# A change to a kernel

A Trainium2 kernel in raw Bass. Each change is traced through the code before it is run; then its result is given, and at the end why.

## The inputs

From the reference program:

~~~python
D_MODEL = 1024
BATCH = 1
SEQ = 512
DEPTH = 1
RET_HEADS = 4
RET_DK = 128
RET_DV = 256
RET_CHUNK = 128
ROPE_BASE = 10000.0
ATT_PATTERNS = ((128, 1), (512, 4), (2048, 16))
ATT_GROUPS = 3
ATT_HEADS_PER_GROUP = 4
ATT_HEADS = ATT_GROUPS * ATT_HEADS_PER_GROUP
ATT_DH = 128
ATT_QBLOCK = 128
REL_BUCKETS = 32
REL_MAX_EXACT = REL_BUCKETS // 2
REL_MAX_DIST = 2048
N_EXPERTS = 32
TOP_K = 4
D_EXPERT = D_MODEL
SWIGLU_LIMIT = 7.0
SWIGLU_ALPHA = 1.702
MOE_BLOCK = 128
EPS = 1e-6
GN_EPS = 1e-5
RET_QK_W = RET_HEADS * RET_DK
RET_V_W = RET_HEADS * RET_DV
ATT_W = ATT_HEADS * ATT_DH
ATT_OUT_W = ATT_HEADS_PER_GROUP * ATT_DH
IN_SPLITS = (RET_QK_W, RET_QK_W, RET_V_W, RET_V_W, ATT_W, ATT_W, ATT_W, D_MODEL, D_MODEL)
IN_W = 9728
MIX_WIDTH = D_MODEL
DA_HEADS = 4
DA_QK_DIM = 64
DA_V_DIM = 2 * DA_QK_DIM
DA_WIDTH = DA_HEADS * DA_V_DIM
GLA_HEADS = 4
GLA_V_DIM = 64
GLA_K_DIM = GLA_V_DIM // 2
GLA_WIDTH = GLA_HEADS * GLA_V_DIM
GLA_GATE_RANK = 16
GLA_GATE_NORM = 16.0
def setup_inputs(seed=0):
    out = dict(first_inputs(seed))
    for name, value in second_inputs(seed + 1).items():
        if name != "x":
            out[name + "_2"] = value
    for name, value in third_inputs(seed + 2).items():
        if name != "x":
            out[name + "_3"] = value
    return out
def setup_inputs(seed=0):
    import zlib
    import numpy as np
    out = dict(_drawn_inputs(seed))
    spreads = {}
    factors = {'b_mlp1': 5.074,
     'b_mlp2': 5.02,
     'rwkv_k_k_3': 6.966,
     'rwkv_ln_w_3': 8.0,
     'rwkv_ln_b_3': 8.0,
     'norm_final_3': 2.692}
    for name, (base, spread) in spreads.items():
        noise = np.random.default_rng([zlib.crc32(name.encode()), seed]).standard_normal(out[name].shape)
        drawn = base * np.exp(spread * noise) if base else spread * noise
        out[name] = jnp.asarray(drawn.astype(out[name].dtype))
    for name, factor in factors.items():
        out[name] = (out[name] * factor).astype(out[name].dtype)
    return out
~~~

## The kernel

This version passes the check below. Parts that the changes do not touch are left out, as marked.

~~~python
import math
from contextlib import ExitStack
from dataclasses import dataclass
from typing import Callable
import numpy as np
import concourse.bass as bass
from concourse import mybir
F32 = mybir.dt.float32
F32R = mybir.dt.float32r
I32 = mybir.dt.int32
ALU = mybir.AluOpType
ACT = mybir.ActivationFunctionType
AX = mybir.AxisListType.X
P = 128
D = 1024
S = 512
NT = S // P
# ... lines 18 to 30 left out
SPLIT = ("ret", "gate_a", "ret_o", "att", "gate_b", "w_o", "b2_qkv", "b2_rest", "b2_out", "b2_up", "b2_down",
# ... lines 32 to 37 left out
        first, _ = self.span.get(stage, (n, n))
# ... lines 39 to 43 left out
def columns(w, *spans):
    width = sum(n for _, n in spans)
    parts, at = [], 0
# ... lines 47 to 54 left out
class Kit:
    def __init__(self, nc, ctx, A, out, stream):
        self.nc, self.ctx, self.A, self.out, self.stream, self.scoped = nc, ctx, A, out, stream, []
# ... lines 58 to 60 left out
        self.ident = self.sb(ctx, "identity", [P, P])
        self.ones = self.sb(ctx, "ones", [P, P])
        self.ps = ctx.enter_context(nc.psum_tensor("psum", [P, 8, 512], F32))
        self.landed = [self.sem(f"slot{i}_landed") for i in range(RING)]
        self.w = self.sb(ctx, "split_w", [P, 2, 2, HALF], F32R)
        self.rounded, self.split, self.first_used = self.sem("rounded"), self.sem("split"), self.sem("first_used")
        split = [n for n, stage in enumerate(stream.stages) if stage in SPLIT]
# ... lines 68 to 81 left out
    def sb(self, ctx, name, shape, dt=F32):
        return ctx.enter_context(self.nc.sbuf_tensor(name, shape, dt))
    def gap(self, ctx, name, nbytes, side="left"):
        ctx.enter_context(self.nc.sbuf_tensor(f"{name}_gap", [P, nbytes // 4], F32, side=side))
    def sem(self, name):
        sem = self.ctx.enter_context(self.nc.semaphore(name))
        self.scoped.append(sem)
        return sem
# ... lines 90 to 104 left out
    def load(self, eng, dst, src, **kw):
        eng.dma_start(dst, src, **kw).then_inc(self.loads, 16)
        self.loads_n += 16
# ... lines 108 to 114 left out
    def act_root_table(self, scratch):
        self.act_link(self.nc.scalar.activation(scratch[:, 0:1], self.ones[:, 0:1], ACT.Sqrt))
    def dve_link(self, ins):
        self.dve_order_n += 1
        ins.then_inc(self.dve_order, 1)
        self.nc.vector.wait_ge(self.dve_order, self.dve_order_n)
    def slot(self, n, width=512):
        return self.ring[:, n % RING, :].rearrange("p (k n) -> p k n", n=width)
    def issue(self, sp, n):
        for width, at, cols, src in self.stream.chunks[n]:
            nk = src.shape[1]
            dst = self.ring[:, n % RING, 0:nk * width].rearrange("p (k n) -> p k n", n=width)
            sp.dma_start(dst[:, :, at:at + cols], src).then_inc(self.landed[n % RING], 16)
    def refill(self, sp, first, last):
        for n in range(first, last):
# ... lines 130 to 135 stand in the diff
        w = self.slot(n, width)
        for k in range(nk):
            ins = self.nc.tensor.matmul(out, w[:, k, tile * P:tile * P + m], src[:, k, sub], start=(k == 0),
                                        stop=(k == nk - 1))
# ... lines 140 to 142 left out
def linear(K, stage, kind, src, per_unit, act=None, dve=None, act_runs_ahead=2):
# ... lines 144 to 208 left out
class SplitAhead:
    def __init__(self, K, n):
        self.K, self.nc = K, K.nc
# ... lines 212 to 226 left out
        r0, nr, _ = self.halves_of(n)[place]
# ... lines 228 to 230 left out
        raw, high, _ = self.views(n, place)
# ... lines 232 to 234 left out
    def make_low(self, po, n, place):
        raw, high, low = self.views(n, place)
        po.wait_ge(self.K.rounded, self.number(n, place))
        self.nc.gpsimd.tensor_tensor(low, raw, high.bitcast(F32), ALU.subtract).then_inc(self.K.split, 1)
# ... lines 239 to 244 left out
class Onward(SplitAhead):
# ... lines 246 to 256 left out
    def products(self, pe):
        K, nc = self.K, self.nc
        n, lowered = self.first, self.norm.lowered
        _, nr, _ = self.halves_of(n)[0]
        pe.wait_ge(K.split, self.number(n, 0))
# ... lines 262 to 277 left out
class SourceAhead(SplitAhead):
# ... lines 279 to 293 left out
    def low(self, ve, i):
        ve.wait_ge(self.a_high, i + 1)
        part = self.part_of(i)
        self.nc.vector.tensor_tensor(part[:, 1, :, :], self.src[:, 2 * i:2 * i + 2, :], part[:, 0, :, :].bitcast(F32),
                                     ALU.subtract).then_inc(self.a_split, 1)
    def products(self, pe):
        K, n, x = self.K, self.first, self.part_of(0)
        pe.wait_ge(K.split, self.number(n, 0))
# ... lines 302 to 309 left out
class SplitWeights(SplitAhead):
    def __init__(self, K, stage, last=None):
# ... lines 312 to 332 left out
    def ready(self, pe, n, place):
        pe.wait_ge(self.K.split, self.number(n, place))
# ... lines 335 to 345 left out
    def tiles(self, pe, n, pair, out, count=2):
# ... lines 347 to 382 left out
def linear_split(K, stage, kind, src, per_unit, act=None, dve=None, act_runs_ahead=2, paired=True, tiles=None,
                 after=None, guests=(), lead=None, parts=None, hold=False, loads=None, onward=None,
# ... lines 385 to 397 left out
    with ExitStack() as ctx:
        W = SplitWeights(K, stage)
        rows_of = {}
        for j in range(units):
            at = 0
# ... lines 403 to 541 left out
        def scalar(sc, follow=None):
# ... lines 543 to 555 left out
        def vector(ve, follow=None):
# ... lines 557 to 597 left out
class Columns:
    def __init__(self, K, name, vectors, ctx, cols=None):
        self.K, self.vectors, self.at, r = K, vectors, {}, 0
# ... lines 601 to 607 left out
        self.loaded, self.turned, self.copied = (K.sem(f"{name}_{s}") for s in ("loaded", "turned", "copied"))
    def sp(self, sp):
        for key, v in self.vectors:
            n, at = v.shape[0] // P, self.at[key]
            sp.dma_start(self.raw[at:at + n, :], v.rearrange("(k p) -> k p", p=P)).then_inc(self.loaded, 16)
    def pe(self, pe, bank):
        K, r = self.K, self.n
# ... lines 615 to 620 left out
    def __init__(self, K, name, ctx, scale, shift, dst=None, pair=None, xn=None, junk=None):
        self.K, self.nc, self.scale, self.shift, self.dst, self.pair = K, K.nc, scale, shift, dst, pair
# ... lines 623 to 625 left out
        self.inverted, self.normed, self.turned, self.high = (n_(s) for s in ("inverted", "normed", "turned", "high"))
# ... lines 627 to 631 left out
        self.sd = K.sb(ctx, f"{name}_sd", [P, NT])
# ... lines 633 to 705 left out
class Modulation:
    def __init__(self, K, stage, ctx, c_cols, bias_cols, bias, gates, mods, gains, vector, sections, chunk, part_banks,
                 total_banks):
        self.K, self.nc, self.c, self.bias_cols, self.bias = K, K.nc, c_cols, bias_cols, bias
# ... lines 710 to 721 left out
    def part(self, i):
# ... lines 723 to 733 left out
        K, nc = self.K, self.nc
# ... lines 735 to 747 left out
        K, ahead = self.K, len(self.part_banks)
# ... lines 749 to 770 left out
    def dve_section(self, ve, i):
        K, nc, out, s = self.K, self.nc, self.total(i), self.sections[i]
        sec, half = s // 2, s % 2
        ve.wait_ge(self.summed, i + 1)
        if sec in (2, 5):
            ve.wait_ge(self.loaded, 16 * self.gate_loads)
            gate = self.gates[:, sec // 3, half * 512:(half + 1) * 512]
# ... lines 778 to 855 left out
        self.K, self.nc, self.gain = K, K.nc, gain
# ... lines 857 to 862 left out
        self.sd = K.sb(ctx, f"{name}_sd", [P, NT])
# ... lines 864 to 909 left out
        sums, sd, r = (K.sb(ctx, f"turnover_{s}", [P, 2, NT]) for s in ("sums", "sd", "r"))
# ... lines 911 to 986 left out
def add_residual(K, stage, src, per_unit, gate=None, norm=None, final=None, guests=(), lead=None, parts=None, loads=None,
                 onward=None, source=None):
    nc = K.nc
    tiles, after = K.sem(f"{stage}_tiles"), norm or final
    gated = K.sem(f"{stage}_gated")
# ... lines 992 to 1004 left out
RH, RDK, RDV = 4, 128, 256
# ... lines 1006 to 1043 left out
    nc, A = K.nc, K.A
    first, _ = K.stream.span["ret"]
# ... lines 1046 to 1054 left out
        raw, qk, t1 = K.hT[:, 0:2, :], K.hT[:, 2:4, :], K.hT[:, 4:6, :]
        y = K.hT[:, 6:8, :].rearrange("p a (t n) -> p (a t) n", n=RDV)
        W = SplitWeights(K, "ret")
# ... lines 1058 to 1063 left out
        sd = K.sb(ctx, "ret_sdv", [P, NT])
        bias = BiasTables(K, name, ctx, rel, hot, jobs, AG * AH, 2,
                          [K.hT[:, a:a + 3, :].rearrange("p a n -> p (a n)") for a in (5, 2)])
        ps = K.ps
# ... lines 1068 to 1220 left out
        self.K, self.nc, self.rel, self.hot_dram, self.jobs, self.heads = K, K.nc, rel, hot_dram, jobs, heads
# ... lines 1222 to 1239 left out
        for i, (head, q0, w, _, _, _) in enumerate(self.jobs):
# ... lines 1241 to 1243 left out
        for i, (_, _, w, step, base, table) in enumerate(self.jobs):
# ... lines 1245 to 1262 left out
        self.K, self.nc, n_ = K, K.nc, lambda s: K.sem(f"b2_lam_{s}")
# ... lines 1264 to 1270 left out
        A = self.K.A
# ... lines 1272 to 1278 left out
        K, nc, gq, lv = self.K, self.nc, self.gq, self.lv
# ... lines 1280 to 1288 left out
        K, nc = self.K, self.nc
# ... lines 1290 to 1294 left out
    first, _ = K.stream.span["att"]
# ... lines 1296 to 1300 left out
    ps = K.ps
    with ExitStack() as ctx:
        qk = K.hT[:, 0:6, :]
        W = SplitWeights(K, "att", last)
# ... lines 1305 to 1478 left out
class RouteTables:
    def __init__(self, K, ctx, leave, A, gates):
        right = lambda name, shape, dt=F32: ctx.enter_context(K.nc.sbuf_tensor(f"rt_{name}", shape, dt, side="right"))
        self.K, self.A, self.gates = K, A, gates
        self.w, self.b, self.tri = right("w", [P, KD, EXPERTS]), right("b", [P, EXPERTS]), right("tri", [P, P])
# ... lines 1484 to 1491 left out
        K, A = self.K, self.A
# ... lines 1493 to 1517 left out
        K, nc, raw, slots = self.K, self.K.nc, self.b1_raw, self.slots
# ... lines 1519 to 1535 left out
def route(K, R, mix):
    nc = K.nc
    A = K.A
    logit_done, masked, placed = K.sem("rt_logits"), K.sem("rt_masked"), K.sem("rt_placed")
# ... lines 1540 to 1544 left out
    posm, gate, gsplit, h_rows = mix.posm, mix.gate, mix.gsplit, mix.rows[0]
# ... lines 1546 to 1548 left out
    E = EXPERTS
    with ExitStack() as ctx:
        w, b, tri, code, number = R.w, R.b, R.tri, R.code, R.number
# ... lines 1552 to 1555 left out
        mask, before = K.sb(ctx, "rt_mask", [P, NT + 2, E]), K.sb(ctx, "rt_before", [P, NT + 1, E])
# ... lines 1557 to 1562 left out
        part, sums = B["ye"][:, 0:S], K.sb(ctx, "rt_sums", [P, E])
# ... lines 1564 to 1726 left out
class Experts:
    def __init__(self, K, bufs):
        self.K, self.nc, self.B = K, K.nc, bufs
# ... lines 1730 to 1757 left out
    def dve_low(self, ve, u, j):
        ve.wait_ge(self.high, u * PER + (j + 2))
        flat = lambda a: a.rearrange("p a n -> p (a n)")
# ... lines 1761 to 1765 left out
    def split(self, part, eng, u, js, ahead):
        for j in js:
            if j < PER:
                part(eng, u, j)
            elif ahead:
                part(eng, u + 1, j - PER)
    def dve_pick(self, ve, v, first=False):
# ... lines 1773 to 1776 left out
        at, pos = B["unit_at"][:, bass.ds(v, 1)], B["ps_posm"][:, :, bass.ds(e, 1)]
# ... lines 1778 to 1782 left out
    def dve_stage(self, ve, v, first=False):
# ... lines 1784 to 1794 left out
    def dve_xe_low(self, ve, v):
        B = self.B
        ve.wait_ge(self.xe_high, v + 1)
        flat = lambda part: B["xe"][:, part, :, :].rearrange("p k n -> p (k n)")
# ... lines 1799 to 1808 left out
    def dve_unit(self, ve, u, ahead=True):
# ... lines 1810 to 1899 left out
    def act_unit(self, sc, u, ahead=True):
# ... lines 1901 to 1946 left out
        nc, ps, B = self.nc, self.K.ps, self.B
# ... lines 1948 to 1992 left out
        sb = lambda name, shape, dt=F32: K.sb(ctx, f"moe_{name}", shape, dt)
        lane = lambda i: K.hT[:, i, :].rearrange("p (b n) -> p b n", b=2)
        self.units, self.rows = units, rows
        self.posm, self.gate = sb("posm", [P, NT, EXPERTS]), sb("gate", [P, NT, EXPERTS])
        self.gsplit, self.gT = sb("gsplit", [P, NT, 3, EXPERTS], F32R), sb("gT", [3 * EXPERTS, S], F32R)
        unit_e, unit_f, unit_at, _ = units
# ... lines 1999 to 2026 left out
def mixture(K, mix):
    nc, A, ring = K.nc, K.A, K.stream
# ... lines 2029 to 2032 left out
    after, B, X, y_started, y_complete = SplitAhead(K, last), mix.B, mix.X, mix.y_started, K.sem("moe_y_complete")
# ... lines 2034 to 2114 left out
def block1(K):
    nc, A = K.nc, K.A
    with ExitStack() as ctx:
# ... lines 2118 to 2120 left out
        C = Columns(K, "b1_cols", [("c", A["c"][0]), ("g_mix", A["g_mix"][0]), ("g_ffn", A["g_ffn"][0]),
# ... lines 2122 to 2169 left out
        with ExitStack() as mctx:
# ... lines 2171 to 2173 left out
            rows = [nc.dram_tensor(f"moe_{s}_rows", (ROWS, D), F32, kind="Internal").ap() for s in ("h", "y")]
# ... lines 2175 to 2218 left out
DH, DQK, DV = 4, 64, 128
GH, GDK, GDV, GC = 4, 32, 64, 64
# ... lines 2221 to 2245 left out
def group_norm(K, name, view, groups, width, eps, centre=False):
    nc = K.nc
    var, root = K.sem(f"{name}_var"), K.sem(f"{name}_root")
    with ExitStack() as ctx:
        sq = K.sb(ctx, f"{name}_sq", [P, groups, width])
        ms = K.sb(ctx, f"{name}_ms", [P, groups])
        sd = K.sb(ctx, f"{name}_sd", [P, groups])
        spread = ms[:, :].unsqueeze(2).to_broadcast([P, groups, width])
        with nc.Block() as block:
            @block.vector
            def _(ve):
# ... lines 2257 to 2262 left out
                nc.vector.tensor_scalar(ms[:, :], ms[:, :], 1.0 / width, eps, ALU.mult, ALU.add).then_inc(var, 1)
# ... lines 2264 to 2267 left out
            def _(sc):
                sc.wait_ge(var, 1)
                nc.scalar.activation(sd[:, :], ms[:, :], ACT.Sqrt).then_inc(root, 1)
def turn_tiles(K, name, sources, dests, scale=None):
    nc = K.nc
    turned, copied = K.sem(f"{name}_turned"), K.sem(f"{name}_copied")
# ... lines 2274 to 2289 left out
def diff_attention(K, name, qT, kT, v, TB, neg_lam, a_out, ss, M, G):
    nc, ps = K.nc, K.ps
    scores, biased, maxed, softmax, mixed, turned, pT_ready, av, stored = (
        K.sem(f"{name}_{n}") for n in "scores biased maxed softmax mixed turned pT av stored".split())
    U, BEGIN = DH * NT, 1
    mod_first, mod_last = K.stream.span["mod3"]
    ahead = SplitAhead(K, mod_last)
    with ExitStack() as ctx:
# ... lines 2298 to 2305 left out
        with nc.Block() as block:
# ... lines 2307 to 2314 left out
            def _(pe):
# ... lines 2316 to 2322 left out
                                               kT[r, h, 0:(i + 1) * P], start=True, stop=True)
                    ins.then_inc(scores, 1)
                score(0)
                score(1)
# ... lines 2327 to 2335 stand in the diff
                    ins.then_inc(turned, 1)
                    if u + 2 < U:
                        score(u + 2)
# ... lines 2339 to 2343 left out
                    for j in range(i + 1):
                        ins = nc.tensor.matmul(av_out(u), pT[:, j * P:(j + 1) * P],
                                               v[:, j, h * DV:(h + 1) * DV], start=(j == 0), stop=(j == i))
# ... lines 2347 to 2352 stand in the diff
                    b, n = u % 2, (u % NT + 1) * P
                    sc.wait_ge(maxed, u + 1)
                    for m in range(2):
                        nc.scalar.activation(s[:, b, m, 0:n], s[:, b, m, 0:n], ACT.Exp, bias=nm[:, b, m:m + 1],
# ... lines 2357 to 2359 left out
                for u in range(U):
# ... lines 2361 to 2371 left out
                    nc.scalar.activation(a_out[:, i, h * DV:(h + 1) * DV], av_out(u), ACT.Copy).then_inc(stored, 1)
# ... lines 2373 to 2377 left out
            def _(ve):
                def soften(u):
# ... lines 2380 to 2382 left out
                    if u >= 2:
                        ve.wait_ge(mixed, u - 1)
# ... lines 2385 to 2392 left out
                for u in range(U):
# ... lines 2394 to 2400 left out
                    nc.vector.scalar_tensor_tensor(w[:, b, 0:n], s[:, b, 1, 0:n], l[:, b, 1:2], w[:, b, 0:n],
                                                   ALU.mult, ALU.add).then_inc(mixed, 1)
                    if u + 2 < U:
# ... lines 2404 to 2408 left out
class TailConstants:
    def __init__(self, K, ctx):
        self.K = K
# ... lines 2412 to 2425 stand in the diff
            K.load(sp, self.pw[(g % 2) * 64:(g % 2) * 64 + 64, g // 2, :], A["pool_w_2"][0, g])
        K.load(sp, self.gn[:, :], A["gla_norm_g_2"][0].rearrange("(a n) -> a n", a=1).partition_broadcast(P))
        K.load(sp, self.sg[:, :], A["da_subln_g_2"][0].rearrange("(p a) -> p a", a=1))
def rest_projections(K, pair, rest, glrT, qk, qkT, gq):
    nc, ps = K.nc, K.ps
    first, last = K.stream.span["b2_rest"]
    lr, end = K.stream.span["b2_lr"]
    var, root, squared, normed, turned, copied, lr_copied = (
        K.sem(f"rest_{n}") for n in "var root squared normed turned copied lr".split())
    act0, groups = K.act_evac_n, 2 * NT * 8
    with ExitStack() as ctx:
        W = SplitWeights(K, "b2_rest")
        ms, sd = K.sb(ctx, "rest_ms", [P, groups]), K.sb(ctx, "rest_sd", [P, groups])
        sq = rest[:, 3, 0:2, :].rearrange("p t (g d) -> p (t g) d", d=DQK)
        view = qk[:, :, :, :].rearrange("p a t (g d) -> p (a t g) d", d=DQK)
        turn_bank = (1, 2, 3, 4, 5, 6, 7, 0)
        with nc.Block() as block:
# ... lines 2443 to 2473 left out
            def _(sc):
# ... lines 2475 to 2480 left out
                for j in range(4):
# ... lines 2482 to 2485 left out
                    if j == 2:
                        sc.wait_ge(var, 1)
                        nc.scalar.activation(sd[:, :], ms[:, :], ACT.Sqrt).then_inc(root, 1)
# ... lines 2489 to 2494 left out
            def _(ve):
                for i in range(2 * NT):
                    part = view[:, 8 * i:8 * i + 8, :]
                    K.dve_link(nc.vector.tensor_tensor(sq, part, part, ALU.mult))
                    ins = nc.vector.tensor_reduce(ms[:, 8 * i:8 * i + 8], sq, AX, ALU.add)
# ... lines 2500 to 2503 left out
                nc.vector.tensor_scalar(ms[:, :], ms[:, :], 1.0 / DQK, EPS, ALU.mult, ALU.add).then_inc(var, 1)
                ve.wait_ge(root, 1)
                K.dve_link(nc.vector.reciprocal(ms[:, :], sd[:, :]))
                nc.vector.tensor_tensor(view, view, ms[:, :].unsqueeze(2).to_broadcast([P, groups, DQK]), ALU.mult)\
                    .then_inc(normed, 1)
                ve.wait_ge(K.chunk_used, lr + 1)
                nc.vector.tensor_copy(glrT[:, :], ps[0:16, 0, :]).then_inc(lr_copied, 1)
# ... lines 2511 to 2527 stand in the diff
        qT, kT = K.sb(ctx, "gla_qT", [P, S]), K.sb(ctx, "gla_kT", [P, S])
        at = K.sb(ctx, "gla_at", [P, NT, GH, P])
        dec = K.sb(ctx, "gla_decb", [P, 8])
        st = K.sb(ctx, "gla_st", [P, 8, GH * GDV])
        kvm = K.sb(ctx, "gla_kvm", [P, GH * GDV])
        gate = K.sb(ctx, "gla_gate", [P, NT, GH * GDV])
        pT = K.sb(ctx, "pool_T", [P, 2, S])
# ... lines 2535 to 2541 stand in the diff
            def _(pe):
                pe.wait_ge(K.loads, K.loads_n)
                for t in range(NT):
                    ins = nc.tensor.matmul(ps[:, 0, t * W:(t + 1) * W], glrT[:, t * P:(t + 1) * P], G.gw[:, :],
                                           start=True, stop=True)
                ins.then_inc(zdone, 1)
                for g in range(4):
                    r = slice((g % 2) * 64, (g % 2) * 64 + 64)
                    for i in range(NT):
                        out = ps[r, 6 + g // 2, i * P:(i + 1) * P]
                        ins = nc.tensor.matmul(out, u[:, i, g * 64:(g + 1) * 64], G.band[:, g, 0 if i == 0 else 1, :],
                                               start=True, stop=(i == 0))
                        if i:
# ... lines 2555 to 2564 stand in the diff
                pe.wait_ge(pool_copied, 1)
                for g in range(4):
                    r = slice((g % 2) * 64, (g % 2) * 64 + 64)
# ... lines 2568 to 2573 stand in the diff
                    ins = nc.tensor.transpose(ps[:, 5, t * P:(t + 1) * P], en[:, t, :], K.ident[:, :])
                ins.then_inc(turned, 1)
                pe.wait_ge(qk_ready, 2)
                def update(n):
                    t, r = n // 2, slice((n % 2) * GC, (n % 2 + 1) * GC)
                    if n >= 2:
                        pe.wait_ge(kv_used, n - 1)
                    nc.tensor.matmul(ps[:, n % 2, 0:GH * GDV], el[r, t, :], gv[r, t, :], start=True, stop=True)\
                        .then_inc(kv_done, 1)
                def inside(t):
                    for h in range(GH):
                        nc.tensor.matmul(ps[:, 2 + t // 2, (t % 2) * 256 + h * GDV:(t % 2) * 256 + (h + 1) * GDV],
                                         at[:, t, h, :], gv[:, t, h * GDV:(h + 1) * GDV],
# ... lines 2587 to 2592 stand in the diff
                    r = slice(h * GDK, (h + 1) * GDK)
                    for t in range(NT):
# ... lines 2595 to 2607 stand in the diff
                        ins = nc.tensor.transpose(ps[:, 4 + i, t * P:(t + 1) * P], a_out[:, t, i * P:(i + 1) * P],
                                                  K.ident[:, :])
                    ins.then_inc(a_turned, 1)
                for n in range(8):
                    t, r = n // 2, slice((n % 2) * GC, (n % 2 + 1) * GC)
                    pe.wait_ge(state_ready, n + 1)
# ... lines 2614 to 2632 stand in the diff
                nc.scalar.activation(flat(az), flat(az), ACT.Ln, bias=1.0).then_inc(lndone, 1)
                sc.wait_ge(pooled, 1)
                nc.scalar.activation(pT[:, :, :], ps[:, 6:8, :], ACT.Copy).then_inc(pool_copied, 1)
# ... lines 2636 to 2644 stand in the diff
                                         bias=0.0).then_inc(pool_out, 1)
# ... lines 2646 to 2654 stand in the diff
                nc.scalar.activation(mixedT[:, 4, :], ps[:, 0, :], ACT.Copy)
            @block.vector
            def _(ve):
                nc.vector.tensor_scalar(ms[:, :], ss[:, :, :].rearrange("p t h -> p (t h)"), 1.0 / DV, EPS, ALU.mult,
# ... lines 2659 to 2664 stand in the diff
                nc.vector.scalar_tensor_tensor(flat(az), flat(z), -1.0, flat(z), ALU.mult, ALU.max).then_inc(absd, 1)
                K.dve_link(nc.vector.tensor_scalar(flat(z), flat(z), 0.0, None, ALU.min))
# ... lines 2667 to 2691 stand in the diff
                    nc.vector.tensor_tensor(kvm[:, :], ps[:, n % 2, 0:GH * GDV], G.hm[:, :], ALU.mult)\
                        .then_inc(kv_used, 1)
# ... lines 2694 to 2719 stand in the diff
    nc = K.nc
    sg = K.sb(ctx, f"{stage}_sig", [P, 2, 2, S])
    def act(j, banks):
        return nc.scalar.activation(sg[:, j % 2, :, :], banks[:, 0:2, :], ACT.Sigmoid)
# ... lines 2724 to 2729 left out
class Later:
    def __init__(self, K, ctx):
        A = K.A
# ... lines 2733 to 2736 left out
        right = lambda name, shape: ctx.enter_context(K.nc.sbuf_tensor(f"b3_{name}", shape, F32, side="right"))
# ... lines 2738 to 2743 left out
def block2(K):
    nc, A = K.nc, K.A
    with ExitStack() as ctx:
        K.later = Later(K, K.later_ctx)
        C = Columns(K, "b2_cols", [("g1", A["attn_norm_g_2"][0]), ("g2", A["ffn_norm_g_2"][0]),
                                   ("pool", A["pool_scale_2"][0])], ctx)
        cols, at = C.cols, C.at
        C3, gates3, mods3 = K.later.cols, K.later.gates, K.later.mods
        mixedT = K.hT
        with ExitStack() as mix:
            qk = K.sb(mix, "b2_qk", [P, 2, NT, 512])
# ... lines 2755 to 2766 left out
            with ExitStack() as heads:
                K.gap(heads, "b2_pair", 32)
                pair = K.sb(heads, "b2_pair", [P, 2, KD, S], F32R)
                with ExitStack() as entry:
# ... lines 2771 to 2773 left out
                    flat = [a.rearrange("p t n -> p (t n)")
# ... lines 2775 to 2781 left out
                qkT = K.hT[:, :, :].rearrange("p (a h) n -> p a h n", a=2)
                rest_projections(K, pair, rest, glrT, qk, qkT, lam.gq[:, 0:1])
            G = TailConstants(K, right)
# ... lines 2785 to 2800 left out
HD = 64
# ... lines 2802 to 2804 left out
RW_T = 4
# ... lines 2806 to 2823 left out
class Prepare:
    def __init__(self, K, ctx, keep, feat, col):
        self.K, self.nc, self.feat, self.col = K, K.nc, feat, col
        n_ = lambda s: K.sem(f"rp_{s}")
        self.loaded, self.padded, self.folded, self.tanhd, self.turned, self.vcopied, self.squared = (
            n_(s) for s in ("loaded", "padded", "folded", "tanh", "turned", "vcopied", "squared"))
# ... lines 2830 to 2835 left out
        right = lambda name, shape: keep.enter_context(K.nc.sbuf_tensor(f"b3_{name}", shape, F32, side="right"))
# ... lines 2837 to 2850 left out
        A = self.K.A
# ... lines 2852 to 2905 left out
    def act_root(self, sc):
        sc.wait_ge(self.clamped, 1)
        self.nc.scalar.activation(self.rn, self.rn, ACT.Sqrt).then_inc(self.root, 1)
    def act_sigmoids(self, sc):
        nc = self.nc
        nc.scalar.activation(self.sgT[:, :], self.feat[:, 13, :], ACT.Sigmoid)
        for c in range(RW_T):
            sc.wait_ge(self.w_done, c + 1)
            nc.scalar.activation(self.ld[:, c, :], self.bank(c), ACT.Sigmoid, bias=self.one("w0", c)).then_inc(self.w_sig, 1)
        for c in range(RW_T):
            sc.wait_ge(self.a_done, c + 1)
            nc.scalar.activation(self.a[:, c, :], self.bank(c), ACT.Sigmoid, bias=self.one("a0", c)).then_inc(self.a_sig, 1)
# ... lines 2918 to 2920 left out
    def act_exps(self, sc, c):
        sc.wait_ge(self.scanned, c + 1)
        self.nc.scalar.activation(self.ld[:, c, :], self.a[:, c, :], ACT.Exp, scale=DECAY_SCALE).then_inc(self.grown, 1)
        sc.wait_ge(self.grown, c + 1)
        self.nc.scalar.activation(self.a[:, c, :], self.a[:, c, :], ACT.Exp, scale=-DECAY_SCALE).then_inc(self.shrunk, 1)
    def dve_begin(self, ve):
        K, nc = self.K, self.nc
# ... lines 2928 to 2971 left out
def forget_sums(K, fcols, neg_f, R):
    nc, ps, A = K.nc, K.ps, K.A
    absd, expd, lnd, spread, summed, loaded = (K.sem(f"ff_{n}") for n in "abs exp ln spread sum loaded".split())
    with ExitStack() as ctx:
        fb = K.sb(ctx, "ff_b", [P, 4])
        tri = K.sb(ctx, "ff_tri", [P, P])
# ... lines 2978 to 2980 left out
        with nc.Block() as block:
            @block.sync
            def _(sp):
                sp.dma_start(fb[:, :], A["fox_f_bias_3"][0].rearrange("(a n) -> a n", a=1).partition_broadcast(P))\
                    .then_inc(loaded, 16)
                sp.dma_start(tri[:, :], A["k_upto"]).then_inc(loaded, 16)
# ... lines 2987 to 3030 left out
def causal_attention(K, qkT, v, neg_f, y, R):
    nc, ps, A = K.nc, K.ps, K.A
    scores, biased, diag, maxed, softmax, turned, pT_ready, av, stored = (
        K.sem(f"ca_{n}") for n in "scores biased diag maxed softmax turned pT av stored".split())
    U = 4 * NT
# ... lines 3036 to 3171 left out
def rwkv_scan(K, feat, beta, decay_end, vtok, y):
    nc, ps, A = K.nc, K.ps, K.A
    n_ = lambda s: K.sem(f"rs_{s}")
    ba_done, ka_done, turned, ba_read, ka_read, t_new, off_ready, xd, x_ready, tx = (
        n_(s) for s in "ba ka turned baread karead tnew off x xready tx".split())
# ... lines 3177 to 3179 left out
    H, L, C, W = RW_H, len(LEVELS), RWKV_C, CT
# ... lines 3181 to 3184 left out
    half = lambda m: slice(m * HD, (m + 1) * HD)
    block_of = lambda t, hh: (hh // 4) * 16 + t * 4 + hh % 4
    with ExitStack() as ctx:
# ... lines 3188 to 3191 left out
        R = K.sb(ctx, "rs_R", [P, NT, H, P])
        tok = K.sb(ctx, "rs_tokb", [P, NT, 2, 512])
        st = K.sb(ctx, "rs_st", [P, 2, RW_T, HD])
        abT, T, TT, X = (K.hT[:, 2 * i:2 * i + 2, :].rearrange("p a (b n) -> p (a b) n", n=C) for i in range(4))
        G = K.hT[:, :, :].rearrange("p a (b c d) -> p (a b) c d", c=RW_T, d=HD)
        at = kappa.rearrange("p a (h d) -> p a h d", d=HD)
        un = alpha.rearrange("p a (h d) -> p a h d", d=HD)
        mask = lambda i, n=BL: masks[:, i, :].unsqueeze(1).to_broadcast([P, n, C])
        ident = mask(4 + L)
# ... lines 3201 to 3435 left out
def rwkv_finish(K, y, ya, R, col, out, source):
    nc, ps, A = K.nc, K.ps, K.A
# ... lines 3438 to 3445 left out
    with ExitStack() as ctx:
        g2 = K.sb(ctx, "rf_g2", [P, 512])
        sq = K.sb(ctx, "rf_sq", [P, NT, 512])
        vT, gate = (K.sb(ctx, f"rf_{s}", [P, RW_T, S]) for s in ("vT", "gate"))
        mean, ms, sd = (K.sb(ctx, f"rf_{s}", [P, 2, groups]) for s in ("mean", "ms", "sd"))
        part = lambda a, h: a[:, 2 * h:2 * h + 2, :].rearrange("p t (g d) -> p (t g) d", d=HD)
# ... lines 3452 to 3560 left out
    W = SplitWeights(K, stage)
# ... lines 3562 to 3627 left out
    nc, A = K.nc, K.A
# ... lines 3629 to 3683 left out
    half = RDK // 2
# ... lines 3685 to 3719 left out
        inside = (f - p >= 0) & (f - p < win)
        eye = (p == f).astype(np.float32)
        head = inside / np.minimum(f + 1, win).astype(np.float32) - eye
        before = ((f + P - p) < win) / np.float32(win)
# ... lines 3724 to 3750 left out
        K = Kit(nc, ctx, A, out, stream)
# ... lines 3752 to 3760 left out
    arrays, A = {}, {}
# ... lines 3762 to 3781 left out
~~~

## The check

Each version is built for the chip and then run in the instruction-level simulator with its race detector on. The run must end, and the outputs must be finite and agree with the reference within bounds. A version can fail by a data race, a semaphore race, a deadlock, NaN or inf, wrong values, a read of memory that it has not written, or a refusal by the build. The simulator fills memory that was never written with NaN and refuses most reads of bytes that still belong to an earlier tile.

## Change 1, to the kernel above

~~~diff
--- before.py
+++ after.py
@@ -130,6 +130,10 @@
             if n + RING < len(self.stream.chunks):
                 sp.wait_ge(self.chunk_used, n + 1)
                 self.issue(sp, n + RING)
+    def idle(self, count, out):
+        n = out.shape[-1]
+        for _ in range(count):
+            self.nc.tensor.matmul(out, self.w[:, 1, 0, 0:P], self.w[:, 1, 1, 0:n], start=True, stop=True)
     def wait_chunk(self, pe, n):
         pe.wait_ge(self.landed[n % RING], self.stream.landed_at[n])
     def use_T(self, pe, n, width, tile, src, out, last, m=P, sub=slice(None), nk=KD):
@@ -2327,9 +2331,11 @@
                 M.pe_begin(pe)
                 for u in range(U):
                     h, i = u // NT, u % NT
-                    pe.wait_ge(mixed, u + 1)
                     if u:
                         pe.wait_ge(pT_ready, u)
+                    if u < 2 or u >= U - 2:
+                        K.idle(6, ps[:, 4, 0:384])
+                    pe.wait_ge(mixed, u + 1)
                     for j in range(i + 1):
                         ins = nc.tensor.transpose(ps[:, 4, j * P:(j + 1) * P], w[:, u % 2, j * P:(j + 1) * P],
                                                   K.ident[:, :])
@@ -2347,6 +2353,7 @@
                     ins.then_inc(av, 1)
                     if section(u) is not None:
                         M.pe_total(pe, section(u))
+                K.idle(12, ps[:, 4, 0:384])
             @block.scalar
             def _(sc):
                 def soften(u):
@@ -2412,14 +2419,14 @@
         sb = lambda name, shape: ctx.enter_context(K.nc.sbuf_tensor(f"tail_{name}", shape, F32, side="right"))
         W = GH * GDK
         self.gw, self.gb = sb("gw", [16, W]), sb("gb", [P, W])
-        self.tri, self.hm = sb("tri", [P, 2, P]), sb("hm", [P, GH * GDV])
+        self.tri, self.hm = sb("tri", [P, 3, P]), sb("hm", [P, GH * GDV])
         self.band, self.pw = sb("band", [P, 4, 3, P]), sb("pw", [P, 2, GDV])
         self.gn, self.sg = sb("gn", [P, GDV]), sb("sg", [P, 1])
     def sp(self, sp):
         K, A = self.K, self.K.A
         K.load(sp, self.gw[:, :], A["gla_gate_w_2"][0])
         K.load(sp, self.gb[:, :], A["gla_gate_b_2"][0].rearrange("(a n) -> a n", a=1).partition_broadcast(P))
-        K.load(sp, self.tri[:, :, :], A["k_gla_tri"])
+        K.load(sp, self.tri[:, 0:2, :], A["k_gla_tri"])
         K.load(sp, self.hm[:, :], A["k_gla_heads"])
         K.load(sp, self.band[:, :, :, :], A["k_pool"])
         for g in range(4):
@@ -2511,17 +2518,17 @@
     K.act_evac_n += 4
 def mixture_tail(K, G, glrT, qk, rest, ss, pool_scale, mixedT):
     nc, ps = K.nc, K.ps
-    zdone, absd, ln_in, lndone, la_ready, cum, sub, expd, decd, qk_ready, turned, qkT_ready, scored, masked = (
-        K.sem(f"gla_{n}") for n in "z abs ln_in ln la cum sub exp dec qk turned qkT scored masked".split())
+    zdone, absd, ln_in, lndone, la_ready, cum, after_ready, expd, decd, qk_ready, turned, qkT_ready, scored, masked = (
+        K.sem(f"gla_{n}") for n in "z abs ln_in ln la cum after exp dec qk turned qkT scored masked".split())
     kv_done, kv_used, state_ready, o_done = (K.sem(f"gla_{n}") for n in "kv kv_used state o".split())
     pooled, pool_copied, pool_mixed, pool_out = (K.sem(f"pool_{n}") for n in "pooled copied mixed out".split())
     a_var, a_root, a_normed, a_turned = (K.sem(f"subln_{n}") for n in "var root normed turned".split())
     gated, g_var, g_root, g_normed, g_turned = (K.sem(f"glan_{n}") for n in "gated var root normed turned".split())
+    g_gated, g_squared = K.sem("glan_gateddone"), K.sem("glan_squared")
     W = GH * GDK
     a_out = qk[:, 0, :, :]
     gqk, gv, gr, u = (rest[:, i, :, :] for i in range(4))
     flat = lambda a: a[:, :, :].rearrange("p t n -> p (t n)")
-    two = lambda b: ps[:, b:b + 2, :].rearrange("p a n -> p (a n)")
     with ExitStack() as ctx:
         z, az, la, el = (qk[:, 1, t, :].rearrange("p (t n) -> p t n", n=W) for t in range(NT))
         eb, en = K.sb(ctx, "gla_eb", [P, NT, W]), K.sb(ctx, "gla_en", [P, NT, W])
@@ -2535,7 +2542,8 @@
         b_out = K.sb(ctx, "b2_bout", [P, NT, GH * GDV])
         ms, sd = K.sb(ctx, "subln_ms", [P, NT * DH]), K.sb(ctx, "subln_sd", [P, NT * DH])
         gms, gsd = K.sb(ctx, "glan_ms", [P, NT * GH]), K.sb(ctx, "glan_sd", [P, NT * GH])
-        sq = at[:, 0:2, :, :].rearrange("p t h n -> p (t h n)")
+        sq_half = lambda half: at[:, half, :, :].rearrange("p h n -> p (h n)")
+        rows_of = lambda a, half: a[:, 2 * half:2 * half + 2, :].rearrange("p t n -> p (t n)")
         by_head = lambda rows: rows.rearrange("p (g d) -> p g d", d=GDV)
         with nc.Block() as block:
             @block.tensor
@@ -2555,10 +2563,12 @@
                             ins = nc.tensor.matmul(out, u[:, i - 1, g * 64:(g + 1) * 64], G.band[:, g, 2, :],
                                                    start=False, stop=True)
                 ins.then_inc(pooled, 1)
+                K.idle(8, ps[:, 3, 0:384])
                 pe.wait_ge(la_ready, 1)
+                pe.wait_ge(after_ready, 1)
                 for t in range(NT):
                     nc.tensor.matmul(ps[:, 1, t * W:(t + 1) * W], G.tri[:, 0, :], la[:, t, :], start=True, stop=True)
-                    nc.tensor.matmul(ps[:, 2, t * W:(t + 1) * W], G.tri[:, 1, :], la[:, t, :], start=True, stop=True)
+                    nc.tensor.matmul(ps[:, 2, t * W:(t + 1) * W], G.tri[:, 2, :], la[:, t, :], start=True, stop=True)
                     ins = nc.tensor.matmul(ps[:, 3, 2 * t:2 * t + 2], la[:, t, :], G.tri[:, 1, 0:P:GC], start=True,
                                            stop=True)
                 ins.then_inc(cum, 1)
@@ -2568,6 +2578,7 @@
                     ins = nc.tensor.matmul(ps[r, 6 + g // 2, :], G.pw[r, g // 2, :], pT[r, g // 2, :], start=True,
                                            stop=True)
                 ins.then_inc(pool_mixed, 1)
+                K.idle(10, ps[:, 4, 0:384])
                 pe.wait_ge(qk_ready, 1)
                 for t in range(NT):
                     nc.tensor.transpose(ps[:, 4, t * P:(t + 1) * P], eb[:, t, :], K.ident[:, :])
@@ -2587,6 +2598,7 @@
                                          start=(t % 2 == 0 and h == 0), stop=True, skip_group_check=True)
                 update(0)
                 update(1)
+                K.idle(3, ps[:, 2, 0:384])
                 pe.wait_ge(qkT_ready, 1)
                 pe.wait_ge(pool_out, 2)
                 for h in range(GH):
@@ -2595,13 +2607,16 @@
                         ins = nc.tensor.matmul(ps[:, 4 + h, t * P:(t + 1) * P], kT[r, t * P:(t + 1) * P],
                                                qT[r, t * P:(t + 1) * P], start=True, stop=True)
                     ins.then_inc(scored, 1)
-                update(2)
+                    K.idle(1, ps[:, 2, 0:384])
+                K.idle(3, ps[:, 2, 0:384])
                 pe.wait_ge(masked, GH)
-                update(3)
-                for t in range(3):
+                for t in range(NT):
                     inside(t)
-                    update(4 + t)
-                inside(3)
+                    K.idle(1, ps[:, 4, 0:384])
+                    if t < 3:
+                        update(2 + t)
+                update(5)
+                update(6)
                 pe.wait_ge(a_normed, 1)
                 for i in range(DH):
                     for t in range(NT):
@@ -2614,19 +2629,21 @@
                     ins = nc.tensor.matmul(ps[r, 2 + t // 2, (t % 2) * 256:(t % 2) * 256 + 256],
                                            qT[:, n * GC:(n + 1) * GC], st[:, n, :], start=False, stop=True,
                                            skip_group_check=True)
-                ins.then_inc(o_done, 1)
+                    if n % 4 == 3:
+                        ins.then_inc(o_done, 1)
                 pe.wait_ge(kv_used, 7)
-                pe.wait_ge(g_normed, 1)
-                for i in range(2):
-                    for t in range(NT):
-                        ins = nc.tensor.transpose(ps[:, i, t * P:(t + 1) * P], b_out[:, t, i * P:(i + 1) * P],
-                                                  K.ident[:, :])
-                    ins.then_inc(g_turned, 1)
+                K.idle(14, ps[:, 0, 0:384])
+                for half in range(2):
+                    pe.wait_ge(g_normed, half + 1)
+                    for i in range(2):
+                        for t in (2 * half, 2 * half + 1):
+                            ins = nc.tensor.transpose(ps[:, i, t * P:(t + 1) * P], b_out[:, t, i * P:(i + 1) * P],
+                                                      K.ident[:, :])
+                        if half:
+                            ins.then_inc(g_turned, 1)
+                K.idle(8, ps[:, 2, 0:384])
             @block.scalar
             def _(sc):
-                nc.scalar.activation(flat(gate), flat(gr), ACT.Sigmoid).then_inc(gated, 1)
-                sc.wait_ge(a_var, 1)
-                nc.scalar.activation(sd[:, :], ms[:, :], ACT.Sqrt).then_inc(a_root, 1)
                 sc.wait_ge(absd, 1)
                 nc.scalar.activation(flat(az), flat(az), ACT.Exp, scale=-1.0).then_inc(ln_in, 1)
                 sc.wait_ge(ln_in, 1)
@@ -2636,9 +2653,10 @@
                 sc.wait_ge(cum, 1)
                 nc.scalar.activation(flat(eb), ps[:, 1, :], ACT.Exp).then_inc(expd, 1)
                 nc.scalar.activation(flat(en), ps[:, 1, :], ACT.Exp, scale=-1.0).then_inc(expd, 1)
+                nc.scalar.activation(flat(el), ps[:, 2, :], ACT.Exp).then_inc(expd, 1)
                 nc.scalar.activation(dec[:, :], ps[:, 3, 0:8], ACT.Exp).then_inc(decd, 1)
-                sc.wait_ge(sub, 1)
-                nc.scalar.activation(flat(el), flat(el), ACT.Exp).then_inc(expd, 1)
+                sc.wait_ge(a_var, 1)
+                nc.scalar.activation(sd[:, :], ms[:, :], ACT.Sqrt).then_inc(a_root, 1)
                 sc.wait_ge(pool_mixed, 1)
                 for i in range(2):
                     nc.scalar.activation(mixedT[:, 6 + i, :], ps[:, 6 + i, :], ACT.Identity, scale=pool_scale[:, i:i + 1],
@@ -2646,9 +2664,16 @@
                 sc.wait_ge(turned, 1)
                 nc.scalar.activation(qT[:, :], ps[:, 4, :], ACT.Copy)
                 nc.scalar.activation(kT[:, :], ps[:, 5, :], ACT.Copy).then_inc(qkT_ready, 1)
+                nc.scalar.activation(flat(gate), flat(gr), ACT.Sigmoid).then_inc(gated, 1)
                 for i in range(DH):
                     sc.wait_ge(a_turned, i + 1)
                     nc.scalar.activation(mixedT[:, i, :], ps[:, 4 + i, :], ACT.Identity, scale=G.sg[:, :], bias=0.0)
+                K.act_root_table(gsd)
+                for half in range(2):
+                    sc.wait_ge(o_done, half + 1)
+                    if half:
+                        sc.wait_ge(g_gated, 1)
+                    nc.scalar.activation(sq_half(half), ps[:, 2 + half, :], ACT.Square).then_inc(g_squared, 1)
                 sc.wait_ge(g_var, 1)
                 nc.scalar.activation(gsd[:, :], gms[:, :], ACT.Sqrt).then_inc(g_root, 1)
                 sc.wait_ge(g_turned, 1)
@@ -2659,6 +2684,8 @@
                                         ALU.add).then_inc(a_var, 1)
                 ve.wait_ge(K.loads, K.loads_n)
                 K.dve_link(nc.vector.tensor_scalar(G.sg[:, :], G.sg[:, :], 1.0 - LAM_INIT, None, ALU.mult))
+                nc.vector.tensor_tensor(G.tri[:, 2, :], G.tri[:, 1, :], G.tri[:, 0, :], ALU.subtract)\
+                    .then_inc(after_ready, 1)
                 ve.wait_ge(zdone, 1)
                 K.dve_link(nc.vector.tensor_tensor(z, ps[:, 0, :].rearrange("p (t n) -> p t n", n=W),
                                                    G.gb[:, :].unsqueeze(1).to_broadcast([P, NT, W]), ALU.add))
@@ -2667,25 +2694,19 @@
                 ve.wait_ge(lndone, 1)
                 K.dve_link(nc.vector.tensor_tensor(flat(la), flat(z), flat(az), ALU.subtract))
                 nc.vector.tensor_scalar(flat(la), flat(la), 1.0 / 16.0, None, ALU.mult).then_inc(la_ready, 1)
+                nc.vector.memset(st[:, 0, :], 0.0).then_inc(state_ready, 1)
+                ve.wait_ge(expd, 1)
+                K.dve_link(nc.vector.scalar_tensor_tensor(eb[:, :, :], gqk[:, :, 0:W], float(GDK) ** -0.5, eb[:, :, :],
+                                                          ALU.mult, ALU.mult))
+                ve.wait_ge(expd, 2)
+                nc.vector.tensor_tensor(en[:, :, :], gqk[:, :, W:], en[:, :, :], ALU.mult).then_inc(qk_ready, 1)
+                ve.wait_ge(expd, 3)
+                nc.vector.tensor_tensor(el, gqk[:, :, W:], el, ALU.mult).then_inc(qk_ready, 1)
                 ve.wait_ge(a_root, 1)
                 K.dve_link(nc.vector.reciprocal(ms[:, :], sd[:, :]))
                 o = a_out.rearrange("p t (h d) -> p (t h) d", d=DV)
                 nc.vector.tensor_tensor(o, o, ms[:, :].unsqueeze(2).to_broadcast([P, NT * DH, DV]), ALU.mult)\
                     .then_inc(a_normed, 1)
-                ve.wait_ge(gated, 1)
-                K.dve_link(nc.vector.tensor_tensor(flat(gate), flat(gate), flat(gr), ALU.mult))
-                K.dve_link(nc.vector.tensor_tensor(by_head(flat(gate)), by_head(flat(gate)),
-                                                   G.gn[:, :].unsqueeze(1).to_broadcast([P, NT * GH, GDV]), ALU.mult))
-                ve.wait_ge(expd, 2)
-                K.dve_link(nc.vector.tensor_copy(flat(z), ps[:, 1, :]))
-                nc.vector.tensor_tensor(flat(el), ps[:, 2, :], flat(z), ALU.subtract).then_inc(sub, 1)
-                ve.wait_ge(decd, 1)
-                K.dve_link(nc.vector.scalar_tensor_tensor(eb[:, :, :], gqk[:, :, 0:W], float(GDK) ** -0.5, eb[:, :, :],
-                                                          ALU.mult, ALU.mult))
-                nc.vector.tensor_tensor(en[:, :, :], gqk[:, :, W:], en[:, :, :], ALU.mult).then_inc(qk_ready, 1)
-                ve.wait_ge(expd, 3)
-                nc.vector.tensor_tensor(el, gqk[:, :, W:], el, ALU.mult).then_inc(qk_ready, 1)
-                nc.vector.memset(st[:, 0, :], 0.0).then_inc(state_ready, 1)
                 def state(n):
                     ve.wait_ge(kv_done, n + 1)
                     ve.wait_ge(state_ready, n + 1)
@@ -2694,26 +2715,37 @@
                     ve.wait_ge(kv_used, n + 1)
                     nc.vector.scalar_tensor_tensor(st[:, n + 1, :], st[:, n, :], dec[:, n:n + 1], kvm[:, :], ALU.mult,
                                                    ALU.add).then_inc(state_ready, 1)
-                state(0)
-                state(1)
                 for h in range(GH):
                     ve.wait_ge(scored, h + 1)
                     nc.vector.tensor_tensor(at[:, :, h, :], ps[:, 4 + h, :].rearrange("p (t n) -> p t n", n=P),
                                             G.tri[:, 0, :].unsqueeze(1).to_broadcast([P, NT, P]), ALU.mult)\
                         .then_inc(masked, 1)
-                for n in range(2, 7):
+                ve.wait_ge(decd, 1)
+                for n in range(7):
                     state(n)
-                ve.wait_ge(o_done, 1)
-                K.dve_link(nc.vector.tensor_copy(flat(b_out), two(2)))
-                K.dve_link(nc.vector.tensor_tensor(sq, flat(b_out), flat(b_out), ALU.mult))
-                K.dve_link(nc.vector.tensor_reduce(gms[:, :], by_head(sq), AX, ALU.add))
+                ve.wait_ge(gated, 1)
+                K.dve_link(nc.vector.tensor_tensor(flat(gate), flat(gate), flat(gr), ALU.mult))
+                K.dve_link(nc.vector.tensor_tensor(by_head(flat(gate)), by_head(flat(gate)),
+                                                   G.gn[:, :].unsqueeze(1).to_broadcast([P, NT * GH, GDV]), ALU.mult))
+                def gated_half(half):
+                    nc.vector.tensor_tensor(rows_of(b_out, half), ps[:, 2 + half, :], rows_of(gate, half), ALU.mult)\
+                        .then_inc(g_gated, 1)
+                def sum_half(half):
+                    ve.wait_ge(g_squared, half + 1)
+                    K.dve_link(nc.vector.tensor_reduce(gms[:, 8 * half:8 * half + 8], by_head(sq_half(half)), AX, ALU.add))
+                ve.wait_ge(o_done, 2)
+                gated_half(1)
+                sum_half(0)
+                gated_half(0)
+                sum_half(1)
                 nc.vector.tensor_scalar(gms[:, :], gms[:, :], 1.0 / GDV, EPS, ALU.mult, ALU.add).then_inc(g_var, 1)
-                K.dve_link(nc.vector.tensor_tensor(flat(b_out), flat(b_out), flat(gate), ALU.mult))
                 ve.wait_ge(g_root, 1)
+                ve.wait_ge(g_gated, 2)
                 K.dve_link(nc.vector.reciprocal(gms[:, :], gsd[:, :]))
-                nc.vector.tensor_tensor(by_head(flat(b_out)), by_head(flat(b_out)),
-                                        gms[:, :].unsqueeze(2).to_broadcast([P, NT * GH, GDV]), ALU.mult)\
-                    .then_inc(g_normed, 1)
+                for half in range(2):
+                    part = by_head(rows_of(b_out, half))
+                    nc.vector.tensor_tensor(part, part, gms[:, 8 * half:8 * half + 8].unsqueeze(2)
+                                            .to_broadcast([P, NT * GH // 2, GDV]), ALU.mult).then_inc(g_normed, 1)
                 ve.wait_ge(g_turned, 2)
                 nc.vector.tensor_copy(mixedT[:, 5, :], ps[:, 1, :])
 def swiglu_up(K, stage, ctx, pair, ffT):
~~~

### Trace

1. Hunks in order.
- `Kit.idle`: new PE helper. It reads `self.w[:, 1, 0, 0:P]` and `self.w[:, 1, 1, 0:n]` and writes a PSUM slice with start=True.
- `diff_attention` PE: `mixed` wait moved below the `pT_ready` wait; 6 idles into bank 4 for u<2 and u>=U-2; 12 more after the loop.
- `TailConstants`: `tri` grows from [P,2,P] to [P,3,P]; the load fills 0:2.
- `mixture_tail` names: `sub` becomes `after_ready`; new `g_gated`, `g_squared`; `two` and `sq` replaced by `sq_half`, `rows_of`.
- Tail PE: idles in banks 3, 4, 2, 4, 0, 2; bank 2 product uses `tri[:, 2]`; updates reordered; `o_done` twice; final transposes by halves.
- Tail ACT: sigmoid and subln root moved; exp of bank 2 straight into `el`; root-table preload; two Squares.
- Tail DVE: builds `tri[:, 2]`; q/k scaling, norm, masks and states reordered; gating by halves.

2. Operands of `idle`. `w` is [P,2,2,HALF] in F32R; the stationary operand is 128 columns and the moving one 384, both in SBUF, with 384 fp32 = 1536 bytes in one 2 KiB bank. That is legal for TensorE. The earlier split stage `b2_qkv` uses the same split buffer, so filled bytes are expected there. No idle result is read: every later use of those banks must be checked for a start.

3. Does an idle in `diff_attention` hit bank 4 while it is read? Bank 4 holds the transposes of unit u, copied to `pT`. For u=1, `pe.wait_ge(pT_ready, 1)` precedes the idles, so the copy of unit 0 is over. At u=U-1 the wait is `pT_ready` U-1. At u=0 no copy has begun. After the loop, the `av` product of unit U-1 has read its `pT`, so a wait for `pT_ready` U must stand in the left-out lines 2339 to 2343; the single-named `pT` needs it. The following transposes overwrite bank 4 from column 0. Moving `mixed` later changes nothing else: it still precedes the transposes that read `w`.

4. Who writes `K.w` during `diff_attention`? `ahead = SplitAhead(K, mod_last)` splits weights in advance, and `make_low` writes its low view on GpSimd after `rounded`. Do these writes cover place 1, which idle reads through `w[:, 1, ...]`? The calls (lines 2307 to 2314 and 2373 to 2377) and `views` are left out. If place 1 were written there, the last idles would be unordered with it. The printed lines show ahead consumers waiting only for `self.number(n, 0)`, and the helper picks index 1. This stays open, without a shown fault. In `mixture_tail` no GpSimd block or weight split appears between the PE, ACT and DVE bodies.

5. `tri[:, 2]`. DVE waits `K.loads`, subtracts 0 from 1 and increments `after_ready`; PE waits `after_ready` 1 before the first use. The product is then total minus running sum, which is what the old `ps[:, 2] - z` gave. `el` is exp of that, so the value is the same up to rounding. Growth is 512 bytes per partition; no total can be formed.

6. Bank 3 and bank 4 idles before `la_ready` and `qk_ready`. Bank 3 gets its real products later with start=True on columns 0:8; ACT reads them only after `cum`. Bank 4 has no reader until `turned`. Both close.

7. Bank 2 idles after `update(1)`. ACT reads bank 2 for `el` and increments `expd` to 3; DVE waits 3, then makes `qk_ready` 2; PE waits `qk_ready` 2 before. Closed. Banks 0 and 1 for `update(0)` and `update(1)`: bank 0 was read for `z` ahead of `la_ready`; bank 1 by `eb` and `en`, covered by `expd` 2. Closed.

8. Bank 3 and `dec`. DVE once waited `decd` before `qk_ready`; now only before the states. Can `inside(2)` overwrite columns 0:8 while ACT reads them? PE waits `qkT_ready`, incremented by the kT copy, queued on ACT after the `dec` exp. The Trainium skill (PSUM page) calls ScalarE's queue strict FIFO, so the earlier read is over. DVE reads `dec` after `decd` 1. Closed.

9. Has-written bits in bank 2. The idles set columns 0:384, then `inside(0)`, h=0 uses start=True. By the PSUM page that clears the whole bank's bits, so h=1..3 and t=1 overwrite. Bank 3 does the same at t=2. Idles between `inside` calls go to bank 4, so no partial sum is cleared. The n loop then adds with start=False onto set columns. Closed. Bank 4 there was last read for mask h=0, and PE waited `masked` 4.

10. Updates and states by hand. PE: update 0, 1, masks, inside(0), `update(2)` waits `kv_used` 1. DVE passes the norm, the four masks and `decd`, then state(0) has `kv_done` 1 and `state_ready` 1. PE `update(3)` waits 2, `update(4)` waits 3, `update(5)` waits 4, `update(6)` waits 5; state(3) needs only `kv_done` 4. No cycle. `state_ready` reaches 8 for n=7.

11. Could the earlier norm wait on DVE block? `a_root` needs ACT past `cum` and `a_var`, then PE's `cum`, which needs `la_ready` and `after_ready`, both already given. ACT then needs `pool_mixed`, which PE gives before `qk_ready`. `pool_out` 2 and `qkT_ready` follow. No cycle. `a_normed` comes before the masks and PE waits for it later.

12. q/k scaling. `eb` waits `expd` 1, `en` waits 2, `el` waits 3; ACT increments in that order. The `eb` write is linked before `en` increments `qk_ready`. PE transposes both after 1. Closed.

13. Halved group norm. n=3 finishes bank 2 (`o_done` 1), n=7 bank 3 (2). ACT squares bank 2 into `at[:, 0]`; every `inside` read of `at` is earlier on PE. DVE meanwhile waits `o_done` 2 and reads bank 3 in `gated_half(1)`. ACT takes bank 3 only after `g_gated` 1. DVE takes bank 2 only after `g_squared` 1 through `sum_half(0)`. The two never share a bank, which the PSUM page would make a collision.

14. Shapes: `sq_half` is 4*128=512, by head 8x64, into `gms` 0:8 and 8:16. `rows_of` is 2*256=512. Squares come from the ungated bank, as before. `g_gated` 2 precedes the scaling of `b_out`, and the gate products are linked before use.

15. Root preload: it writes `gsd[:, 0:1]` with an ACT link; the real Sqrt overwrites all of `gsd` after `g_var`, and DVE reads after `g_root`. The sigmoid now follows the copies; DVE still waits `gated`. `gate` and `gr` have no other writer.

16. Ending. Idles into bank 0 follow `kv_used` 7, the last read of it. Transposes: half 0 after `g_normed` 1, half 1 after 2, increments only in half 1, so `g_turned` 1 means all of bank 0 and 2 all of bank 1. The last idles hit bank 2, whose ACT and DVE readers precede `g_root` and `g_normed`. Closed.

17. Weighing. All printed orders, banks and values of the tail hold. The riskiest new access there is the overwrite of bank 3 beside `dec`, closed by `pe.wait_ge(qkT_ready, 1)`. What remains is step 4: a race on `K.w` place 1, resting on unseen lines. The forecast is a pass, with a data race as the alternative.

Verdict before the run: it passes the check (chance of passing: 66 in 100).

### Result

The version passed the check. It also gave the right result on a Trainium2 chip.

## Why change 1 passed

A near version failed with a data race:

~~~text
PsumBankConflict: PSUM bank conflict (core 0): Activation READ(psum) and the earlier PE WRITE(psum) both use PSUM bank 5, partitions 0-31, and nothing orders them: the earlier instruction is PE instruction #9777 and engine Activation is only synchronized with PE instructions through #9769.
Prior Instruction I-8821 :  PE Matmult out=[dt.float32@psum_set+2816:[[4096, 128], [1, 256]]] in=[dt.float32r@split_w_set+3072:[[4096, 128], [1, 256]], dt.float32r@split_w_set+2048:[[4096, 128], [1, 128]]] start_tensor_calc=True stop_tensor_calc=True tile_size=(128, 128) tile_position=(0, 0) 
[cut]
~~~

From that version to this one (the hunks that bear on the fault; 7 others are left out):

~~~diff
--- before.py
+++ after.py
@@ -2332,9 +2332,9 @@
                 for u in range(U):
                     h, i = u // NT, u % NT
-                    if u < 2 or u >= U - 2:
-                        K.idle(8, ps[:, 5, 2 * DV:])
-                    pe.wait_ge(mixed, u + 1)
                     if u:
                         pe.wait_ge(pT_ready, u)
+                    if u < 2 or u >= U - 2:
+                        K.idle(6, ps[:, 4, 0:384])
+                    pe.wait_ge(mixed, u + 1)
                     for j in range(i + 1):
                         ins = nc.tensor.transpose(ps[:, 4, j * P:(j + 1) * P], w[:, u % 2, j * P:(j + 1) * P],
@@ -2354,5 +2354,5 @@
                     if section(u) is not None:
                         M.pe_total(pe, section(u))
-                K.idle(14, ps[:, 5, 2 * DV:])
+                K.idle(12, ps[:, 4, 0:384])
             @block.scalar
             def _(sc):
~~~

It holds because the filler products are kept off any bank whose reader they are not ordered with. Code: `K.idle(6, ps[:, 4, 0:384])` stands after `pe.wait_ge(pT_ready, u)`, so the copy of the previous unit's transposes out of bank 4 is over. The last `K.idle(12, ps[:, 4, 0:384])` needs `pT_ready` U. Its wait is not printed, but likely stands before the `av` products that read `pT`.

The near version ran `K.idle(8, ps[:, 5, 2 * DV:])` ahead of the `pT_ready` and `mixed` waits, and `K.idle(14, ps[:, 5, 2 * DV:])` after the loop. The message's output offset 2816 is 5*512 + 256, with 256 columns: exactly that slice. The reader, likely `nc.scalar.activation(a_out..., av_out(u), ACT.Copy)`, was synchronized with PE only through #9769, and the idle was #9777. Which of the two idle calls made it is not shown.

The deciding rule comes from the message and the PSUM page: two engines must not be unordered on one bank and quadrant. Separate columns do not help. The page says that such overlap raises `PSUM_COLLISION` on the chip. The near version's own chip behaviour is not run.

The trace in hindsight. The forecast was right. Step 3 decided it: it placed the idles in bank 4 and tied them to `pT_ready`. One clause is false: step 15 says that `gate` has no other writer, but DVE multiplies `flat(gate)` in place twice; this is harmless, since both writes follow `ve.wait_ge(gated, 1)`. Step 3's wait for `pT_ready` U rested on left-out lines. Step 4 rested on unseen calls about `K.w` place 1; the pass settles for the simulator that no race or unwritten read was met there, while the correct chip output shows only that run's result. Step 8 closes bank 3 through the ACT queue; a further chain exists, since `inside(2)` follows `update(3)`, which waits `kv_used` 2, given after `ve.wait_ge(decd, 1)`.

When filler matmuls are added to keep TensorE busy, take each target bank whole and list every ScalarE or VectorE read or write of it: for an earlier access find the wait or barrier before the filler that ends it, for a later one its own wait on a PE increment at or after the filler; unused columns of a bank still being read are not free.
